# A change to a kernel

A Trainium2 kernel in Tile. Each change is traced through the code before it is run; then its result is given, and at the end why.

## The inputs

From the reference program:

~~~python
D_MODEL = 2048
BATCH = 1
SEQ = 256
DEPTH = 1
N_MIXERS = 4
GROUP_WIDTH = D_MODEL // N_MIXERS
GDN_HEADS = 4
GDN_HEAD_DIM = GROUP_WIDTH // GDN_HEADS
MLSTM_HEADS = 4
MLSTM_HEAD_DIM = GROUP_WIDTH // MLSTM_HEADS
RGLRU_BLOCKS = 4
RGLRU_BLOCK_DIM = GROUP_WIDTH // RGLRU_BLOCKS
RGLRU_C = 8.0
RWKV_HEAD_DIM = 64
RWKV_HEADS = GROUP_WIDTH // RWKV_HEAD_DIM
RWKV_DECAY_LORA = 64
RWKV_A_LORA = 64
RWKV_GATE_LORA = 128
CONV_WIDTH = 4
CHUNK = 64
FFN_HIDDEN = -(-8 * D_MODEL // (3 * 256)) * 256
NORM_EPS = 1e-6
RWKV_LN_EPS = 64e-5
GDN_COLS = 4 * GROUP_WIDTH + 2 * GDN_HEADS
MLSTM_COLS = 4 * GROUP_WIDTH + 2 * MLSTM_HEADS
RGLRU_COLS = 2 * GROUP_WIDTH
RWKV_COLS = 3 * GROUP_WIDTH + RWKV_DECAY_LORA + RWKV_A_LORA + RWKV_GATE_LORA
IN_COLS = GDN_COLS + MLSTM_COLS + RGLRU_COLS + RWKV_COLS
MIXER_SPLITS = [GDN_COLS, GDN_COLS + MLSTM_COLS, GDN_COLS + MLSTM_COLS + RGLRU_COLS]
_first_inputs = first_inputs
_narrow_inputs = first_inputs
MEM_LEN = 256
def setup_inputs(seed=0):
    out = dict(first_inputs(seed))
    for name, value in second_inputs(seed + 1).items():
        if name != "x":
            out[name + "_2"] = value
    return out
def setup_inputs(seed=0):
    import zlib
    import numpy as np
    out = dict(_drawn_inputs(seed))
    spreads = {}
    factors = {'mem_2': 8.0,
     'norm_in_g_2': 8.0,
     'norm_mem_g_2': 8.0,
     'w_in_2': 8.0,
     'w_mem_kv_2': 8.0,
     'w_proj_a_2': 8.0,
     'w_proj_b_2': 8.0,
     'w_proj_m_2': 8.0,
     'w_out_2': 8.0}
    for name, (base, spread) in spreads.items():
        noise = np.random.default_rng([zlib.crc32(name.encode()), seed]).standard_normal(out[name].shape)
        drawn = base * np.exp(spread * noise) if base else spread * noise
        out[name] = __import__('jax').numpy.asarray(drawn.astype(out[name].dtype))
    for name, factor in factors.items():
        out[name] = (out[name] * factor).astype(out[name].dtype)
    return out
~~~

## The kernel

This version passes the check below. Parts that the changes do not touch are left out, as marked.

~~~python
import math
from contextlib import ExitStack
import numpy as np
import concourse.bacc as _bacc
import concourse.bass as bass
import concourse.tile as tile
from concourse import mybir
from concourse.bass_utils import run_bass_kernel_spmd
F32 = mybir.dt.float32
F32R = mybir.dt.float32r
AF = mybir.ActivationFunctionType
OP = mybir.AluOpType
AX = mybir.AxisListType
P = 128
S = 256
D = 2048
KT = D // P
SLAB = 256
# ... lines 19 to 24 left out
VECS = [
# ... lines 26 to 31 left out
VOFF = {}
_n = 0
for _name, _w in VECS:
    VOFF[_name] = _n
    _n += _w
NVEC = _n
ROWS = [
# ... lines 39 to 47 left out
def _constants():
# ... lines 49 to 55 left out
    for m in (1, 2, 4, 8, 16, 32, 64):
        cols = np.array([c for c in range(P) if (c // m) % 2 == 1])[None, :]
# ... lines 58 to 75 left out
def _late_constants():
    half = 64
# ... lines 78 to 83 left out
    for step, window in ((1, 10 ** 6), (1, 128), (4, 512), (16, 2048)):
        for dt_, in ((0,), (P,), (0,)):
            delta = t + dt_ - s
            ok = (delta >= 0) & (delta <= window) & (delta % step == 0)
            parts.append(np.where(ok, 0.0, NEG))
    return np.ascontiguousarray(np.concatenate(parts, axis=1).astype(np.float32))
LATE = _late_constants()
class Net:
    def __init__(self, ctx, tc, I, O, dbg=None):
        self.tc, self.nc, self.I, self.O, self.dbg = tc, tc.nc, I, O, dbg
        tp = lambda **k: ctx.enter_context(tc.tile_pool(**k))
        self.cp = tp(name="const", bufs=1)
# ... lines 96 to 102 stand in the diff
        self.bg = []
        self.rate = 3
        self.uid = 0
    def name(self, s):
        self.uid += 1
        return f"{s}_{self.uid}"
    def T(self, s="t"):
# ... lines 110 to 115 stand in the diff
        return self.hp.tile([P, 512], F32R, tag="split", name=self.name(s))
    def M(self, s="m"):
        return self.pm.tile([P, 512], F32, tag="m", name=self.name(s))
    def sm(self, shape, s="s"):
        n = self.name(s)
        return self.sp.tile([P] + shape, F32, tag=n, name=n)
    def bc(self, s):
        return self.sp.tile([P, S], F32, tag="bc", bufs=3, name=self.name(s))
# ... lines 124 to 126 left out
    def v(self, k, i):
        o = VOFF[k] + i
        return self.vec[:, o:o + 1]
    def row(self, k):
        o = ROFF[k]
        if o >= 144:
            h = self.H(k)
            self.nc.gpsimd.dma_start(h, self.I["rowp"][:, o:o + 512])
            return h
        return self.rowp[:, o:o + dict(ROWS)[k]]
    def step(self, n=1):
        for _ in range(n):
# ... lines 139 to 144 left out
    def drain(self):
        while self.bg:
            self.step()
# ... lines 148 to 163 left out
    def pieces(self, src, kt):
        nc = self.nc
# ... lines 166 to 172 stand in the diff
                hi = self.wp.tile([P, 4, SLAB], F32R, tag="hi", name=self.name("hi"))
                lo = self.wp.tile([P, 4, SLAB], F32R, tag="lo", name=self.name("lo"))
                nc.scalar.activation(hi[:, :g], raw[:, g0:g0 + g], AF.Copy)
                nc.vector.tensor_sub(lo[:, :g], raw[:, g0:g0 + g], hi[:, :g].bitcast(F32))
                yield k0 + g0, g, hi, lo
            k0 += kp
    def slab(self, src, xs, mode, evac):
        nc = self.nc
        kt = len(xs)
        acc = [self.pa.tile([P, 512], F32, tag="acc", name=self.name("acc")) for _ in range(2)]
        for k0, g, hi, lo in self.pieces(src, kt):
            for kk in range(g):
                k = k0 + kk
                first, last = k == 0, k == kt - 1
                for j in range(2):
                    cs = slice(j * P, (j + 1) * P)
                    if mode == "ws":
                        nc.tensor.matmul(acc[j], hi[:, kk, cs], xs[k], start=first, stop=False)
                        nc.tensor.matmul(acc[j][:, :S], lo[:, kk, cs], xs[k][:, :S], start=False, stop=last)
                    else:
                        a = acc[j][:, :SLAB]
                        nc.tensor.matmul(a, xs[k][:, cs], hi[:, kk], start=first, stop=False)
                        nc.tensor.matmul(a, xs[k][:, cs], lo[:, kk], start=False, stop=False)
                        nc.tensor.matmul(a, xs[k][:, S + j * P:S + (j + 1) * P], hi[:, kk], start=False, stop=last)
            self.step(self.rate)
# ... lines 198 to 206 stand in the diff
        nc = self.nc
        nc.scalar.activation(xs[:, :S], src, AF.Copy, scale=g)
        nc.vector.scalar_tensor_tensor(xs[:, S:], src, g, xs[:, :S].bitcast(F32), op0=OP.mult, op1=OP.subtract)
    def split(self, h, src):
        nc = self.nc
        nc.scalar.activation(h[:, :S], src, AF.Copy)
        nc.vector.tensor_sub(h[:, S:], src, h[:, :S].bitcast(F32))
    def add_sq(self, acc, src, first, scale=1.0):
        nc = self.nc
        if first:
# ... lines 217 to 226 left out
    def rsqrt(self, out, src, scale, eps="eps"):
        self.nc.scalar.activation(out, src, AF.Sqrt, bias=self.c(eps), scale=scale)
        self.nc.vector.reciprocal(out, out)
    def row_bcast(self, col, out):
        m = self.M("rb")
        for t in range(2):
            self.mm(m[:, t * P:(t + 1) * P], col[:, t:t + 1].to_broadcast([P, P]), self.c("ident"))
        self.nc.vector.tensor_copy(out, m[:, :S])
    def rms(self, acc):
        col = self.sm([2], "rcol")
        self.rsqrt(col, self.sum_cols(acc), 1.0 / D)
# ... lines 238 to 240 left out
    def load(self):
        nc, I = self.nc, self.I
# ... lines 243 to 257 stand in the diff
        self.omm = self.sm([14], "omm")
        nc.vector.tensor_scalar(self.omm, self.vec[:, o:o + 14], -1.0, 1.0, op0=OP.mult, op1=OP.add)
# ... lines 260 to 265 stand in the diff
        gw = self.gw.rearrange("p (k n) -> p k n", n=16)
        nc.scalar.activation(gh, gw, AF.Copy)
        nc.vector.tensor_sub(gl, gw, gh.bitcast(F32))
        sq = self.T2("xsq")
        m = self.M("gates")
        for k in range(KT):
            self.split_of(self.xs[k], self.xT[k], self.v("attn_norm", k))
            self.add_sq(sq, self.xT[k], k == 0)
        for t in range(2):
            a = m[:, t * 16:(t + 1) * 16]
            for k in range(KT):
                xh = self.xs[k][:, t * P:(t + 1) * P]
                xl = self.xs[k][:, S + t * P:S + (t + 1) * P]
                nc.tensor.matmul(a, xh, gh[:, k], start=k == 0, stop=False)
# ... lines 280 to 285 stand in the diff
        bc = lambda k: self.row(k).unsqueeze(1).to_broadcast([P, 2, 4])
        z = self.sm([20], "z")
        za, zf, zl = (z[:, i:i + 8].rearrange("p (a b) -> p a b", b=4) for i in (0, 8)), None, z[:, 16:20]
        za, zf = za
        nc.vector.tensor_tensor(za, g[:, :, 0:4], bc("gdn_dt_bias"), op=OP.add)
        nc.vector.scalar_tensor_tensor(zf, g[:, :, 12:16], -1.0, bc("mlstm_b_f"), op0=OP.mult, op1=OP.subtract)
        o = VOFF["rglru_lambda"]
        nc.vector.tensor_scalar(zl, self.vec[:, o:o + 4], -1.0, None, op0=OP.mult)
        sp = self.softplus(z, 20)
        ea = self.sm([4], "ea")
        nc.scalar.activation(ea, self.row("gdn_a_log"), AF.Exp)
        self.g_gdn = self.sm([2, 4], "ggdn")
        nc.vector.scalar_tensor_tensor(self.g_gdn, sp[:, 0:8].rearrange("p (a b) -> p a b", b=4), -1.0,
                                       ea.unsqueeze(1).to_broadcast([P, 2, 4]), op0=OP.mult, op1=OP.mult)
# ... lines 300 to 310 stand in the diff
        nc = self.nc
        a, u, s, s2, p = (self.sm([n], "sp") for _ in range(5))
        nc.scalar.activation(a, z, AF.Abs)
        nc.scalar.activation(u, a, AF.Exp, scale=-1.0)
        nc.vector.tensor_scalar(s, u, 2.0, None, op0=OP.add)
# ... lines 316 to 319 left out
        for d in (15, 13, 11, 9, 7, 5, 3, 1):
            nc.vector.tensor_tensor(p, p, s2, op=OP.mult)
            nc.vector.tensor_scalar(p, p, 2.0 / d, None, op0=OP.add)
        nc.vector.tensor_tensor(p, p, s, op=OP.mult)
        nc.vector.scalar_tensor_tensor(p, z, 0.0, p, op0=OP.max, op1=OP.add)
        return p
    def u_evac(self, store, i0, pad):
# ... lines 327 to 333 stand in the diff
                nc.vector.tensor_tensor(u[:, pad:pad + S], e, self.rbc, op=OP.mult)
                store[i0 + j] = u
        return evac
    def conv(self, u, name, ntile, i, bias=None):
# ... lines 338 to 340 left out
        if bias is None:
            nc.scalar.activation(y, u[:, 0:S], AF.Copy, scale=w(0))
# ... lines 343 to 358 left out
    def inverse(self, N, top, out, slot):
# ... lines 360 to 362 left out
        first = lambda ap, m: ap.rearrange("p a (q h m) -> p a q h m", h=2, m=m)[:, :, :, 0, :]
        pk = lambda ap, m: ap.rearrange("p a (q m) -> p a q m", m=m)
        mask = lambda m: self.c(f"lv{m}").rearrange("p (q m) -> p q m", m=m).unsqueeze(1)
        A, V, T = (four(self.H(n)) for n in "AVT")
# ... lines 367 to 403 left out
    def rwkv(self, u, mix):
        nc, I = self.nc, self.I
# ... lines 406 to 410 left out
        nc.gpsimd.dma_start(w2[:64, :], I["rwkv_w2"])
        nc.gpsimd.dma_start(a2[64:, :], I["rwkv_a2"])
# ... lines 413 to 435 stand in the diff
        kkr = []
        ks = []
        for c in range(4):
            k = shifted(4 + c)
            ks.append(k)
            kr = self.T2("kr")
            nc.vector.tensor_scalar(kr, k, self.v("rwkv_k_k", c), None, op0=OP.mult)
            sq = self.T2("ksq")
            nc.scalar.activation(sq, kr, AF.Square)
            for t in range(2):
                self.mm(mk[:, t * 8 + 2 * c:t * 8 + 2 * c + 2], sq[:, t * P:(t + 1) * P], self.c("hsel"))
            kkr.append(kr)
            yield
        self.rsqrt(kn, mk[:, :16].rearrange("p (a b) -> p a b", a=2), 1.0)
        kx = []
        for t in range(2):
            h = self.H("kx")
# ... lines 453 to 468 stand in the diff
            nc.gpsimd.memset(p[:, :, 0:1], 1.0)
# ... lines 470 to 493 stand in the diff
                for par in range(2):
                    dst = bk.rearrange("p (a b) q s -> p a b q s", b=2)[:, :, par, w if par == 0 else 1 - w]
                    s4 = lambda ap: ap.rearrange("p (a b s) -> p a b s", b=2, s=64)[:, :, par]
                    nc.vector.tensor_tensor(dst, s4(src), s4(pi), op=OP.mult)
            BK.append(bk)
            r = shifted(c)
            rk = self.T2("rk")
# ... lines 501 to 516 stand in the diff
        yout = []
        for t in range(2):
# ... lines 519 to 523 left out
            nc.scalar.activation(Vt, m, AF.Copy)
            for par in range(2):
                uv = self.H("UV")
                ub = slice(64 * par, 64 * par + 64)
                vb = slice(64 - 64 * par, 128 - 64 * par)
# ... lines 529 to 615 left out
            sq = self.H("ysq")
# ... lines 617 to 622 left out
            mg = self.M("g")
# ... lines 624 to 633 left out
    def gdn(self, u, zt, mix):
# ... lines 635 to 637 left out
        b4 = lambda col: col.unsqueeze(2).to_broadcast([P, 4, P])
        mg = self.M("G")
# ... lines 640 to 643 left out
        E = []
# ... lines 645 to 657 left out
        eG = self.sm([4], "eG")
        nc.scalar.activation(eG, Gc[:, 1], AF.Exp)
        kd = self.sm([4], "kd")
        nc.vector.tensor_tensor(kd, glast, Gc[:, 0], op=OP.subtract)
        nc.scalar.activation(kd, kd, AF.Exp)
        yield
        mn = self.M("qn")
        q, k = [], []
# ... lines 666 to 680 stand in the diff
        fk = self.sm([2, 4], "fk")
        nc.vector.tensor_tensor(fk, rk, self.beta, op=OP.mult)
        nc.vector.tensor_tensor(kd, kd, rk[:, 0], op=OP.mult)
        rG = self.sm([4], "rG")
        nc.vector.scalar_tensor_tensor(rG, eG, -1.0, fk[:, 1], op0=OP.mult, op1=OP.mult)
        yield
        bv = []
        vs = []
# ... lines 689 to 695 stand in the diff
            m = f4(self.M("v"))
# ... lines 697 to 703 stand in the diff
        m = f4(self.M("kd"))
        for h in range(4):
            self.tr(m[:, h], k[h][:, C(0)])
        kdt = f4(self.H("kdt"))
        nc.vector.tensor_tensor(kdt, m, b4(kd), op=OP.mult)
        yield
        inv, at, invs = [None, None], [], []
        for t in range(2):
# ... lines 712 to 714 left out
            kb = f4(self.H("kb"))
# ... lines 716 to 726 left out
            A = f4(self.H("attn"))
# ... lines 728 to 736 left out
        for t in range(2):
# ... lines 738 to 767 left out
            if t == 1:
                nc.vector.tensor_tensor(o, o, mo, op=OP.add)
                nc.vector.tensor_tensor(o, o, b4(rq[:, t]), op=OP.mult)
            else:
                nc.vector.tensor_tensor(o, mo, b4(rq[:, t]), op=OP.mult)
            sq = f4(self.H("osq"))
            nc.scalar.activation(sq, o, AF.Square)
            ss = self.sm([4], "oss")
# ... lines 776 to 782 stand in the diff
        self.back(yout, mix, 0)
        yield
    def mlstm(self, u, vt, ot, mix):
# ... lines 786 to 788 left out
        b4 = lambda col: col.unsqueeze(2).to_broadcast([P, 4, P])
# ... lines 790 to 801 left out
        for pair in range(2):
# ... lines 803 to 808 left out
            for hh in range(2):
# ... lines 810 to 814 left out
                cb.append(cm)
            yield
        em = self.sm([2, 4], "em")
        nc.vector.tensor_tensor(em, mc[:, :8].rearrange("p (a b) -> p a b", a=2), Bc, op=OP.add)
        nc.scalar.activation(em, em, AF.Exp, scale=-1.0)
        Ws = []
        for h in range(4):
            w = self.H("W")
            nc.vector.tensor_scalar(w[:, :S], cb[h], ec[:, 0, h:h + 1], 0.0, op0=OP.subtract, op1=OP.max)
# ... lines 824 to 830 stand in the diff
        qk = []
# ... lines 832 to 838 stand in the diff
        for h in range(4):
            m = self.M("S")
# ... lines 841 to 855 left out
        for t in range(2):
# ... lines 857 to 866 left out
            sq = self.H("hsq")
# ... lines 868 to 877 left out
    def rglru(self, u, mix):
        nc, I = self.nc, self.I
        wa, wx = self.H("wa"), self.H("wx")
        nc.gpsimd.dma_start(wa, I["rglru_w_a"])
        nc.gpsimd.dma_start(wx, I["rglru_w_x"])
        yield
        st = []
        for n in range(4):
            x = self.conv(u[n], "rglru_conv", 4, n, bias=self.v("rglru_conv_b", n))
            u[n] = None
            m = self.M("ri")
# ... lines 889 to 904 stand in the diff
            yield
# ... lines 906 to 912 stand in the diff
        for n in range(4):
            g = self.T2("ge")
# ... lines 915 to 921 left out
    def memory(self):
        nc, I = self.nc, self.I
        sq = self.T2("msq")
        for k in range(KT):
            t = self.T2("mem")
            nc.gpsimd.dma_start(t, I["memT"][:, k * S:(k + 1) * S])
            self.split_of(self.xs[k], t, self.v("norm_mem_g_2", k))
            self.add_sq(sq, t, k == 0)
        self.mcol, self.mbc = self.rms(sq)
        self.mk = [None] * 8
        self.mv = [[None] * 4, [None] * 4]
        def ev_k(j0):
# ... lines 934 to 947 stand in the diff
        for s in range(4):
            self.slab(I["w_mem"][s], self.xs, "ws", ev_k(2 * s))
        for s in range(4):
            self.slab(I["w_mem"][4 + s], self.xs, "as", ev_v(s))
    def residual(self, src, hs, after=None):
        nc = self.nc
# ... lines 954 to 960 stand in the diff
                    if after:
                        after(k)
            return evac
        for s in range(8):
            self.slab(src[s], hs, "ws", ev(s))
    def block1(self):
        nc, I = self.nc, self.I
        mix = [None] * 16
        w = I["w_in"]
# ... lines 970 to 974 left out
        self.bg.append(self.rwkv(ur, mix))
        ug = [None] * 12
        for s in range(6):
            self.slab(w[7 + s], self.xs, "ws", self.u_evac(ug, 2 * s, 3))
        def tok(dst, func):
            def make(s):
                def evac(acc):
                    for t in range(2):
                        nc.scalar.activation(dst[t][:, s * SLAB:(s + 1) * SLAB], acc[t][:, :SLAB], func,
# ... lines 984 to 992 stand in the diff
            self.slab(w[15 + s], self.xs, "ws", self.u_evac(um, 2 * s, 3))
        vt = [self.H("vm") for _ in range(2)]
        ot = [self.H("om") for _ in range(2)]
# ... lines 996 to 1002 stand in the diff
            self.slab(w[23 + s], self.xs, "ws", self.u_evac(ul, 2 * s, 3 if s < 2 else 0))
        self.bg.append(self.rglru(ul, mix))
        if "nomem" not in (self.dbg or ""):
            self.memory()
        self.drain()
        if self.dbg and "mix" in self.dbg:
            for k in range(16):
                t = self.T2("dbg")
# ... lines 1011 to 1016 stand in the diff
            self.add_sq(sq, self.xT[k], k == 0)
        self.residual(I["w_out"], mix, after)
        if self.dbg and "x1" in self.dbg:
            for k in range(16):
                nc.sync.dma_start(self.O["dx1"][k * P:(k + 1) * P], self.xT[k])
        self.ffn(sq)
    def ffn(self, sq):
        nc, I = self.nc, self.I
        _, rbc = self.rms(sq)
# ... lines 1026 to 1035 left out
        for half in range(2):
# ... lines 1037 to 1065 left out
        self.rbc2 = self.bc("rbc2")
        self.row_bcast(self.rcol2, self.rbc2)
        r1b = self.bc("r1b")
        self.row_bcast(r1, r1b)
        for k in range(KT):
            nc.vector.scalar_tensor_tensor(self.xT[k], self.xT[k], self.v("final_norm", k), r1b, op0=OP.mult, op1=OP.mult)
    def rope_evac(self, dst, i0):
        nc = self.nc
        def evac(acc):
            for j in range(2):
                e = self.total(acc[j])
                o = self.T2("ro")
                t = self.T2("rt")
                nc.vector.tensor_tensor(o, e, self.cosr, op=OP.mult)
                nc.vector.tensor_tensor(t[:64], e[64:], self.sinr[64:], op=OP.mult)
                nc.vector.tensor_tensor(t[64:], e[:64], self.sinr[:64], op=OP.mult)
                nc.vector.tensor_tensor(o, o, t, op=OP.add)
                dst[i0 + j] = o
        return evac
    def row_evac(self, dst, i0, func=None):
        nc = self.nc
        def evac(acc):
            for j in range(2):
                e = self.total(acc[j])
                nc.vector.tensor_tensor(e, e, self.rbc2, op=OP.mult)
                if func is not None:
                    nc.scalar.activation(e, e, func)
                dst[i0 + j] = e
        return evac
    def tok_evac(self, dst, j0):
        nc = self.nc
        def evac(acc):
            for t in range(2):
                o = self.T2("v")
                nc.scalar.activation(o, acc[t][:, :SLAB], AF.Copy, scale=self.rcol2[:, t:t + 1])
                dst[t][j0] = o
        return evac
    def probs(self, p, blocks, scale, m):
        nc = self.nc
        l = []
        for t, cs in enumerate(blocks):
# ... lines 1107 to 1109 left out
            nc.vector.tensor_scalar(nm, mx, -scale, None, op0=OP.mult)
# ... lines 1111 to 1114 left out
    def mem_attn(self, qm, zm, ym):
        nc = self.nc
        C = lambda t: slice(t * P, (t + 1) * P)
        for h in range(4):
# ... lines 1119 to 1135 left out
            nc.scalar.activation(pt, m, AF.Copy)
            yield
            m = self.M("o")
            for d in range(2):
                for s in range(2):
                    self.mm(m[:, d * S:(d + 1) * S], self.mv[s][h][:, C(d)], pt[:, s * S:(s + 1) * S], s == 0, s == 1)
            yield
            for d in range(2):
                y = self.T2("y")
                nc.vector.tensor_tensor(y, m[:, d * S:(d + 1) * S], zm[2 * h + d], op=OP.mult)
                hh = self.HR("ym")
                self.split(hh, y)
                ym[2 * h + d] = hh
                zm[2 * h + d] = qm[2 * h + d] = self.mk[2 * h + d] = None
            for t in range(2):
                self.mv[t][h] = None
            yield
    def head_scores(self, q, k, mask):
# ... lines 1154 to 1159 left out
        nc.vector.tensor_tensor(p[:, :384], m[:, :384], mask, op=OP.add)
        return p
    def transposed(self, p):
        m = self.M("PT")
        for b in range(3):
            self.tr(m[:, b * P:(b + 1) * P], p[:, b * P:(b + 1) * P])
        pt = self.H("PT")
        self.nc.scalar.activation(pt[:, :384], m[:, :384], AF.Copy)
        return pt
    def attn(self, groups, heads, z, y):
        nc = self.nc
        scale = P ** -0.5
        blocks = [slice(0, P), slice(P, 384)]
        for h in range(heads):
            ps, st = [], []
            for q, k, v, mask in groups:
                p = self.head_scores(q[h], k[h], mask)
                q[h] = k[h] = None
                ps.append(p)
                yield
                st.append(self.probs(p, blocks, scale, None))
# ... lines 1181 to 1207 left out
            n = len(groups)
            for g, (q, k, v, mask) in enumerate(groups):
                vs = slice((h % 2) * P, (h % 2) * P + P)
                self.mm(m[:, :S], v[0][h // 2][:, vs], pts[g][:, :S], g == 0, False)
                self.mm(m[:, P:S], v[1][h // 2][:, vs], pts[g][:, S:384], False, g == n - 1)
            yield
            t = self.T2("y")
            nc.vector.tensor_tensor(t, m[:, :S], z[h], op=OP.mult)
            z[h] = None
            hh = self.HR("y")
            self.split(hh, t)
            y[h] = hh
            yield
    def block2(self):
        nc, I = self.nc, self.I
        w = I["w_in_2"]
        late = [self.H("late") for _ in range(4)]
        tab = self.H("tab")
        nc.gpsimd.dma_start(tab, I["late"][:, :512])
        for g in range(4):
            nc.gpsimd.dma_start(late[g][:, :384], I["late"][:, 512 + g * 384:512 + (g + 1) * 384])
        rb = self.rbc2.unsqueeze(1).to_broadcast([P, 2, S])
# ... lines 1230 to 1232 left out
        mask = [late[g][:, :384] for g in range(4)]
        S_ = lambda s, mode, ev: self.slab(w[s], self.xs, mode, ev)
# ... lines 1235 to 1240 left out
        qa, ka, za, ya = ([None] * 8 for _ in range(4))
        va = [[None] * 4, [None] * 4]
        for s in range(4):
            S_(s, "ws", self.rope_evac(qa, 2 * s))
        for s in range(4):
            S_(4 + s, "ws", self.rope_evac(ka, 2 * s))
        for s in range(4):
            S_(8 + s, "as", self.tok_evac(va, s))
        for s in range(4):
            S_(12 + s, "ws", self.row_evac(za, 2 * s, AF.Silu))
        self.drain()
        self.bg.append(self.attn([(qa, ka, va, mask[0])], 8, za, ya))
        qb, kb = [None] * 12, [None] * 12
        vb = [[None] * 6, [None] * 6]
        zb, yb = [None] * 4, [None] * 4
        for s in range(6):
            S_(16 + s, "ws", self.rope_evac(qb, 2 * s))
        for s in range(6):
            S_(22 + s, "ws", self.rope_evac(kb, 2 * s))
        self.drain()
        for s in range(6):
            S_(28 + s, "as", self.tok_evac(vb, s))
        for s in range(2):
            S_(34 + s, "ws", self.row_evac(zb, 2 * s, AF.Silu))
        groups = [(qb[4 * g:4 * g + 4], kb[4 * g:4 * g + 4], [vb[t][2 * g:2 * g + 2] for t in range(2)], mask[1 + g])
                  for g in range(3)]
        qb = kb = vb = None
        self.bg.append(self.attn(groups, 4, zb, yb))
        merged = [None] * 16
        def branch(gs, src, y, first, last):
            for s in range(8):
                sg = [None, None]
                S_(gs + s, "ws", self.row_evac(sg, 0, AF.Sigmoid))
                def evac(acc):
                    for j in range(2):
                        k = 2 * s + j
                        e = self.total(acc[j])
                        nc.vector.tensor_tensor(e, e, sg[j], op=OP.mult)
                        if not first:
                            nc.vector.tensor_tensor(e, e, merged[k], op=OP.add)
                        if last:
                            h = self.HR("mg")
                            self.split(h, e)
                            e = h
                        merged[k] = e
                self.slab(src[s], y, "ws", evac)
        branch(60, I["w_pm"], ym, True, False)
        ym = None
        branch(44, I["w_pa"], ya, False, False)
        ya = None
        self.drain()
        branch(52, I["w_pb"], yb, False, True)
        sq = self.T2("fsq")
# ... lines 1294 to 1296 left out
        _, rbc = self.rms(sq)
# ... lines 1298 to 1301 left out
def body(tc, I, O, dbg=None):
# ... lines 1303 to 1314 left out
def _lay(d):
# ... lines 1316 to 1322 left out
    cols = [(r, r + 1792), (0, 2048), (g, g + 2048), (m, m + 1024)]
# ... lines 1324 to 1342 left out
    vec = [a[k].reshape(n, P).T for k, n in VECS]
    out["vec"] = np.ascontiguousarray(np.concatenate(vec, axis=1))
    row = np.concatenate([a[k].reshape(-1) for k, n in ROWS])
# ... lines 1346 to 1349 left out
def kernel(**inputs):
    arrays = _lay(inputs)
    nc = _bacc.Bacc("TRN2", target_bir_lowering=False, num_devices=1)
    I = {k: nc.dram_tensor(f"in_{k}_dram", v.shape, mybir.dt.from_np(v.dtype), kind="ExternalInput").ap()
# ... lines 1354 to 1360 left out
~~~

## The check

Each version is built for the chip and then run in the instruction-level simulator with its race detector on. The run must end, and the outputs must be finite and agree with the reference within bounds. A version can fail by a data race, a semaphore race, a deadlock, NaN or inf, wrong values, a read of memory that it has not written, or a refusal by the build. The simulator fills memory that was never written with NaN and refuses most reads of bytes that still belong to an earlier tile. Tile gives a tile its slot at its first write; tiles of one tag take their slots in the order in which the code first writes them, while other ready work may be reordered; a deadlock over slots is found when the kernel is built. The race detector takes semaphore waits and drains, with what follows from them, as order. Queue order serves between TensorE's matmuls and transposes, except in the row-tile case below; on another engine it does not order a compute instruction's write after an earlier compute instruction's read, whatever the distance. It also counts as data races, when nothing orders them, two engines on one PSUM bank and 32-partition quadrant, reads included; two matmuls from different row tiles of one tiling mode into one bank and quadrant; and two Pool instructions in which different Q7 cores both read or both write the same 16 partitions, the cores being counted from each operand's start partition. A wait on an engine's compute instruction covers its earlier compute instructions. Most reads of SBUF or PSUM bytes last written under another tensor's name are refused, padding included.

## Change 1, to the kernel above

~~~diff
--- before.py
+++ after.py
@@ -96,7 +96,9 @@
         self.xp = tp(name="resid", bufs=1)
         self.wp = tp(name="weights", bufs=3)
         self.hp = tp(name="split", bufs=28)
-        self.hq = tp(name="heap", bufs=40)
+        self.hq = tp(name="heap", bufs=28)
+        self.uq = tp(name="cols", bufs=28)
+        self.ep = tp(name="evac", bufs=6)
         self.sp = tp(name="small", bufs=1)
         self.pa = tp(name="acc", bufs=4, space=bass.MemoryType.PSUM)
         self.pm = tp(name="mix", bufs=4, space=bass.MemoryType.PSUM)
@@ -110,6 +112,12 @@
         return self.hq.tile([P, 260], F32, tag="heap", name=self.name(s))
     def T2(self, s="t"):
         return self.T(s)[:, :S]
+    def U(self, s="u"):
+        return self.uq.tile([P, 260], F32, tag="cols", name=self.name(s))
+    def U2(self, s="u"):
+        return self.U(s)[:, :S]
+    def E(self, s="e"):
+        return self.ep.tile([P, S], F32, tag="evac", name=self.name(s))
     def H(self, s="h"):
         return self.hp.tile([P, 512], F32, tag="split", name=self.name(s))
     def HR(self, s="h"):
@@ -166,7 +174,7 @@
         k0 = 0
         while k0 < kt:
             kp = min(8, kt - k0)
-            raw = self.wp.tile([P, 8, SLAB], F32, tag="raw", name=self.name("raw"))
+            raw = self.wp.tile([P, 8, SLAB], F32, tag="raw", bufs=2, name=self.name("raw"))
             nc.sync.dma_start(raw[:, :kp], src[:, k0 * SLAB:(k0 + kp) * SLAB].rearrange("p (k n) -> p k n", n=SLAB))
             for g0 in range(0, kp, 4):
                 g = min(4, kp - g0)
@@ -198,9 +206,9 @@
         evac(acc)
     def total(self, acc):
         nc = self.nc
-        e1 = self.T2("e1")
+        e1 = self.E("e1")
         nc.scalar.activation(e1, acc[:, S:], AF.Copy)
-        e = self.T2("e")
+        e = self.E("e")
         nc.vector.tensor_add(e, acc[:, :S], e1)
         return e
     def split_of(self, xs, src, g):
@@ -243,15 +251,19 @@
         self.cst = self.cp.tile([P, CONST.shape[1]], F32, name="cst")
         self.vec = self.cp.tile([P, NVEC], F32, name="vec")
         self.rowp = self.cp.tile([P, 144], F32, name="rowp")
-        self.xT = [self.xp.tile([P, S], F32, name=f"x{k}") for k in range(KT)]
         self.xs = [self.xp.tile([P, 512], F32R, name=f"xs{k}") for k in range(KT)]
         nc.gpsimd.dma_start(self.vec, I["vec"])
-        for k in range(KT):
-            (nc.scalar if k % 2 else nc.gpsimd).dma_start(self.xT[k], I["xT"][:, k * S:(k + 1) * S])
+        self.load_x()
         self.gw = self.T2("gw")
         nc.sync.dma_start(self.gw, I["w_gates"])
         nc.gpsimd.dma_start(self.cst, I["cst"])
         nc.gpsimd.dma_start(self.rowp, I["rowp"][:, :144])
+    def load_x(self):
+        self.xT = []
+        for k in range(KT):
+            t = self.T2("x")
+            (self.nc.scalar if k % 2 else self.nc.gpsimd).dma_start(t, self.I["xT"][:, k * S:(k + 1) * S])
+            self.xT.append(t)
     def consts(self):
         nc = self.nc
         o = VOFF["rwkv_mu"]
@@ -260,6 +272,19 @@
         o = VOFF["rwkv_k_a"]
         self.oka = self.sm([4], "oka")
         nc.vector.tensor_scalar(self.oka, self.vec[:, o:o + 4], -1.0, 1.0, op0=OP.mult, op1=OP.add)
+        self.half = {}
+        for k, n in (("rwkv_w0", 4), ("rwkv_a0", 4), ("rglru_b_a", 4), ("rglru_b_x", 4)):
+            o = VOFF[k]
+            self.half[k] = self.sm([n], "half")
+            nc.vector.tensor_scalar(self.half[k], self.vec[:, o:o + n], 0.5, None, op0=OP.mult)
+        self.nhalf = self.sm([P], "nhalf")
+        nc.vector.tensor_scalar(self.nhalf, self.row("gdn_norm"), 0.5, None, op0=OP.mult)
+    def sigmoid(self, out, src, scale=0.5, bias=0.0):
+        self.nc.scalar.activation(out, src, AF.Tanh, scale=scale, bias=bias)
+        self.nc.vector.tensor_scalar(out, out, 0.5, 0.5, op0=OP.mult, op1=OP.add)
+    def silu2(self, y, tmp):
+        self.nc.scalar.activation(tmp, y, AF.Tanh, scale=0.5)
+        self.nc.vector.scalar_tensor_tensor(y, tmp, 1.0, y, op0=OP.add, op1=OP.mult)
     def gates(self):
         nc = self.nc
         gh, gl = (self.hq.tile([P, KT, 16], F32R, tag="heap", name=n) for n in ("gh", "gl"))
@@ -280,6 +305,9 @@
                 nc.tensor.matmul(a, xh, gl[:, k], start=False, stop=False)
                 nc.tensor.matmul(a, xl, gh[:, k], start=False, stop=k == KT - 1)
         self.rcol, self.rbc = self.rms(sq)
+        self.xT = None
+        self.hcol = self.sm([2], "hcol")
+        nc.vector.tensor_scalar(self.hcol, self.rcol, 0.5, None, op0=OP.mult)
         g = self.sm([2, 16], "gate")
         for t in range(2):
             nc.vector.tensor_scalar(g[:, t], m[:, t * 16:(t + 1) * 16], self.rcol[:, t:t + 1], None, op0=OP.mult)
@@ -300,11 +328,13 @@
         self.lf = self.sm([2, 4], "lf")
         nc.vector.tensor_scalar(self.lf, sp[:, 8:16].rearrange("p (a b) -> p a b", b=4), -1.0, None, op0=OP.mult)
         self.c_lru = self.sm([4], "clru")
-        nc.vector.tensor_scalar(self.c_lru, sp[:, 16:20], -8.0, None, op0=OP.mult)
+        nc.vector.tensor_scalar(self.c_lru, sp[:, 16:20], -4.0, None, op0=OP.mult)
         self.nc_lru = self.sm([4], "nclru")
-        nc.vector.tensor_scalar(self.nc_lru, sp[:, 16:20], 8.0, None, op0=OP.mult)
+        nc.vector.tensor_scalar(self.nc_lru, sp[:, 16:20], 4.0, None, op0=OP.mult)
         self.beta = self.sm([2, 4], "beta")
-        nc.scalar.activation(self.beta, g[:, :, 4:8], AF.Sigmoid)
+        self.sigmoid(self.beta, g[:, :, 4:8])
+        self.hbeta = self.sm([2, 4], "hbeta")
+        nc.vector.tensor_scalar(self.hbeta, self.beta, 0.5, None, op0=OP.mult)
         self.ig = self.sm([2, 4], "ig")
         nc.vector.tensor_tensor(self.ig, g[:, :, 8:12], bc("mlstm_b_i"), op=OP.add)
     def softplus(self, z, n):
@@ -327,7 +357,7 @@
         nc = self.nc
         def evac(acc):
             for j in range(2):
-                u = self.T("u")
+                u = self.U("u")
                 if pad:
                     nc.gpsimd.memset(u[:, :pad], 0.0)
                 e = self.total(acc[j])
@@ -413,23 +443,20 @@
         nc.gpsimd.dma_start(g2, I["rwkv_g2"])
         yield
         def shifted(i):
-            t = self.T2("sh")
+            t = self.E("sh")
             nc.scalar.activation(t, u[i][:, 1:1 + S], AF.Copy, scale=self.omm[:, i:i + 1])
-            o = self.T2("um")
-            nc.vector.scalar_tensor_tensor(o, u[i][:, 0:S], self.v("rwkv_mu", i), t, op0=OP.mult, op1=OP.add)
+            o = u[i][:, :S]
+            nc.vector.scalar_tensor_tensor(o, o, self.v("rwkv_mu", i), t, op0=OP.mult, op1=OP.add)
             u[i] = None
             return o
-        wa = shifted(12)
-        wat = self.T2("wat")
-        nc.scalar.activation(wat[:64], wa[:64], AF.Tanh)
-        nc.vector.tensor_copy(wat[64:], wa[64:])
-        gl = shifted(13)
-        sgl = self.T2("sgl")
-        nc.scalar.activation(sgl, gl, AF.Sigmoid)
+        wat = shifted(12)
+        nc.scalar.activation(wat[:64], wat[:64], AF.Tanh)
+        sgl = shifted(13)
+        self.sigmoid(sgl, sgl)
         yield
         csel = lambda c: slice(c * P, (c + 1) * P)
         v4 = lambda ap: ap.rearrange("p (c s) -> p c s", s=64)
-        BK, Pp, At, Rt = [], [], [], []
+        BK, At, Rt = [], [], []
         kn = self.sm([2, 8], "kn")
         bon = self.sm([2, 8], "bon")
         mk = self.M("kn")
@@ -453,16 +480,16 @@
             nc.scalar.activation(h.rearrange("p (h d) -> p h d", h=8), kn[:, t].unsqueeze(2).to_broadcast([P, 8, 64]), AF.Copy)
             kx.append(h)
         yield
-        rs = []
         mb = self.M("bon")
+        pc = self.sm([4, 4], "pc")
         for c in range(4):
             m = self.M("wa")
             self.mm(m[:, :S], w2[:, csel(c)], wat)
             self.mm(m[:, S:], a2[:, csel(c)], wat)
             sw = self.T2("sw")
-            nc.scalar.activation(sw, m[:, :S], AF.Sigmoid, bias=self.v("rwkv_w0", c))
+            self.sigmoid(sw, m[:, :S], bias=self.half["rwkv_w0"][:, c:c + 1])
             a = self.T2("a")
-            nc.scalar.activation(a, m[:, S:], AF.Sigmoid, bias=self.v("rwkv_a0", c))
+            self.sigmoid(a, m[:, S:], bias=self.half["rwkv_a0"][:, c:c + 1])
             cs = self.T2("cs")
             nc.vector.tensor_tensor_scan(cs, self.c("reset"), sw, 0.0, op0=OP.mult, op1=OP.add)
             p = self.T("P").rearrange("p (c s) -> p c s", s=65)
@@ -470,24 +497,20 @@
             nc.scalar.activation(p[:, :, 1:], v4(cs), AF.Exp, scale=-DEC)
             pi = self.T2("Pi")
             nc.scalar.activation(pi, cs, AF.Exp, scale=DEC)
-            Pp.append(p)
-            yield
-            k = ks[c]
+            nc.gpsimd.tensor_copy(pc[:, :, c:c + 1], p[:, :, 64:65])
+            yield
+            k2 = ks[c]
             mr = self.M("kb")
             for t in range(2):
                 self.mm(mr[:, t * P:(t + 1) * P], kx[t][:, csel(c)], self.c("ident"))
-            kk = self.T2("kk")
-            nc.vector.tensor_tensor(kk, kkr[c], mr[:, :S], op=OP.mult)
-            kkr[c] = None
-            at = self.T2("At")
-            nc.vector.scalar_tensor_tensor(v4(at), v4(kk), -1.0, Pp[c][:, :, :64], op0=OP.mult, op1=OP.mult)
-            At.append(at)
+            kk = kkr[c]
+            nc.vector.tensor_tensor(kk, kk, mr[:, :S], op=OP.mult)
             b = self.T2("b")
             nc.vector.tensor_tensor(b, kk, a, op=OP.mult)
-            f = self.T2("f")
-            nc.vector.tensor_scalar(f, a, self.v("rwkv_k_a", c), self.oka[:, c:c + 1], op0=OP.mult, op1=OP.add)
-            k2 = self.T2("k2")
-            nc.vector.tensor_tensor(k2, k, f, op=OP.mult)
+            nc.vector.scalar_tensor_tensor(v4(kk), v4(kk), -1.0, p[:, :, :64], op0=OP.mult, op1=OP.mult)
+            At.append(kk)
+            nc.vector.tensor_scalar(a, a, self.v("rwkv_k_a", c), self.oka[:, c:c + 1], op0=OP.mult, op1=OP.add)
+            nc.vector.tensor_tensor(k2, k2, a, op=OP.mult)
             ks[c] = None
             bk = self.H("BK").rearrange("p (c q s) -> p c q s", q=2, s=64)
             for w, src in ((0, b), (1, k2)):
@@ -501,16 +524,10 @@
             nc.vector.scalar_tensor_tensor(rk, r, self.v("rwkv_r_k", c), k2, op0=OP.mult, op1=OP.mult)
             for t in range(2):
                 self.mm(mb[:, t * 8 + 2 * c:t * 8 + 2 * c + 2], rk[:, t * P:(t + 1) * P], self.c("hsel"))
-            rt = self.T2("Rt")
-            nc.vector.tensor_tensor(v4(rt), v4(r), Pp[c][:, :, 1:], op=OP.mult)
-            Rt.append(rt)
+            nc.vector.tensor_tensor(v4(r), v4(r), p[:, :, 1:], op=OP.mult)
+            Rt.append(r)
             yield
         nc.vector.tensor_copy(bon, mb[:, :16].rearrange("p (a b) -> p a b", a=2))
-        pc = self.sm([4, 4], "pc")
-        for c in range(4):
-            nc.gpsimd.tensor_copy(pc[:, :, c:c + 1], Pp[c][:, :, 64:65])
-            Pp[c] = None
-        yield
         vs = [shifted(8 + c) for c in range(4)]
         yield
         M0 = None
@@ -666,15 +683,16 @@
         for i in range(8):
             y = self.conv(u[i], "gdn_conv", 12, i)
             u[i] = None
-            nc.scalar.activation(y, y, AF.Silu)
-            sq = self.T2("sq")
+            sq = self.E("sq")
+            self.silu2(y, sq)
             nc.scalar.activation(sq, y, AF.Square)
             for t in range(2):
                 self.mm(mn[:, t * 8 + i:t * 8 + i + 1], sq[:, C(t)], self.c("ones")[:, :1])
             (q if i < 4 else k).append(y)
             yield
         rn = self.sm([2, 8], "rn")
-        self.rsqrt(rn, mn[:, :16].rearrange("p (a b) -> p a b", a=2), 1.0)
+        self.rsqrt(rn, mn[:, :16].rearrange("p (a b) -> p a b", a=2), 0.25)
+        nc.vector.tensor_scalar(rn, rn, 0.5, None, op0=OP.mult)
         rq = self.sm([2, 4], "rq")
         nc.vector.tensor_scalar(rq, rn[:, :, :4], P ** -0.5, None, op0=OP.mult)
         rk = rn[:, :, 4:]
@@ -689,7 +707,7 @@
         for i in range(4):
             y = self.conv(u[8 + i], "gdn_conv", 12, 8 + i)
             u[8 + i] = None
-            nc.scalar.activation(y, y, AF.Silu)
+            self.silu2(y, self.E("th"))
             vs.append(y)
             yield
         for t in range(2):
@@ -697,7 +715,7 @@
             for h in range(4):
                 self.tr(m[:, h], vs[h][:, C(t)])
             b = f4(self.H("bv"))
-            nc.vector.tensor_tensor(b, m, b4(self.beta[:, t]), op=OP.mult)
+            nc.vector.tensor_tensor(b, m, b4(self.hbeta[:, t]), op=OP.mult)
             bv.append(b)
             yield
         vs = None
@@ -776,7 +794,7 @@
             nc.vector.tensor_reduce(ss, sq, axis=AX.X, op=OP.add)
             self.rsqrt(ss, ss, 1.0 / P)
             nc.vector.tensor_tensor(o, o, b4(ss), op=OP.mult)
-            nc.vector.tensor_tensor(o, o, self.row("gdn_norm").unsqueeze(1).to_broadcast([P, 4, P]), op=OP.mult)
+            nc.vector.tensor_tensor(o, o, self.nhalf.unsqueeze(1).to_broadcast([P, 4, P]), op=OP.mult)
             nc.vector.tensor_tensor(o, o, f4(zt[t]), op=OP.mult)
             yout.append(o.rearrange("p a b -> p (a b)"))
             yield
@@ -824,7 +842,7 @@
             nc.vector.tensor_scalar(w[:, S:S + P], cb[h][:, P:], ec[:, 1, h:h + 1], 0.0, op0=OP.subtract, op1=OP.max)
             nc.scalar.activation(w[:, :384], w[:, :384], AF.Exp, scale=-1.0)
             o = COFF["tri"][0]
-            nc.vector.scalar_tensor_tensor(w[:, :384], w[:, :384], P ** -0.5, self.cst[:, o:o + 384], op0=OP.mult, op1=OP.mult)
+            nc.vector.scalar_tensor_tensor(w[:, :384], w[:, :384], 0.25 * P ** -0.5, self.cst[:, o:o + 384], op0=OP.mult, op1=OP.mult)
             cb[h] = None
             Ws.append(w)
             yield
@@ -832,7 +850,7 @@
         for i in range(8):
             y = self.conv(u[i], "mlstm_conv", 8, i)
             u[i] = None
-            nc.scalar.activation(y, y, AF.Silu)
+            self.silu2(y, self.E("th"))
             qk.append(y)
             yield
         md = self.M("den")
@@ -889,16 +907,16 @@
             self.mm(m[:, :S], wa[:, n * P:(n + 1) * P], x)
             self.mm(m[:, S:], wx[:, n * P:(n + 1) * P], x)
             r, i = self.T2("r"), self.T2("i")
-            nc.scalar.activation(r, m[:, :S], AF.Sigmoid, bias=self.v("rglru_b_a", n))
-            nc.scalar.activation(i, m[:, S:], AF.Sigmoid, bias=self.v("rglru_b_x", n))
-            nc.vector.tensor_tensor(i, i, x, op=OP.mult)
+            nc.scalar.activation(r, m[:, :S], AF.Tanh, bias=self.half["rglru_b_a"][:, n:n + 1], scale=0.5)
+            nc.scalar.activation(i, m[:, S:], AF.Tanh, bias=self.half["rglru_b_x"][:, n:n + 1], scale=0.5)
+            nc.vector.scalar_tensor_tensor(i, i, 1.0, x, op0=OP.add, op1=OP.mult)
             st.append((r, i))
             yield
         for n in range(4):
             r, i = st[n]
             a, t = self.T2("a"), self.T2("th")
-            nc.scalar.activation(a, r, AF.Exp, scale=self.c_lru[:, n:n + 1])
-            nc.scalar.activation(t, r, AF.Tanh, scale=self.nc_lru[:, n:n + 1])
+            nc.scalar.activation(a, r, AF.Exp, scale=self.c_lru[:, n:n + 1], bias=self.c_lru[:, n:n + 1])
+            nc.scalar.activation(t, r, AF.Tanh, scale=self.nc_lru[:, n:n + 1], bias=self.nc_lru[:, n:n + 1])
             nc.scalar.activation(r, a, AF.Square)
             nc.vector.scalar_tensor_tensor(t, r, 1.0, t, op0=OP.add, op1=OP.mult)
             st[n] = (a, i, t)
@@ -906,7 +924,7 @@
         for n in range(4):
             a, i, t = st[n]
             nc.scalar.activation(t, t, AF.Sqrt)
-            nc.vector.tensor_tensor(i, i, t, op=OP.mult)
+            nc.vector.scalar_tensor_tensor(i, i, 0.5, t, op0=OP.mult, op1=OP.mult)
             nc.vector.tensor_tensor_scan(t, a, i, 0.0, op0=OP.mult, op1=OP.add)
             st[n] = t
             yield
@@ -934,14 +952,14 @@
             def evac(acc):
                 for j in range(2):
                     e = self.total(acc[j])
-                    o = self.T2("mk")
+                    o = self.U2("mk")
                     nc.vector.tensor_tensor(o, e, self.mbc, op=OP.mult)
                     self.mk[j0 + j] = o
             return evac
         def ev_v(j0):
             def evac(acc):
                 for t in range(2):
-                    o = self.T2("mv")
+                    o = self.U2("mv")
                     nc.scalar.activation(o, acc[t][:, :SLAB], AF.Copy, scale=self.mcol[:, t:t + 1])
                     self.mv[t][j0] = o
             return evac
@@ -954,7 +972,7 @@
         def ev(s):
             def evac(acc):
                 for j in range(2):
-                    e1 = self.T2("e1")
+                    e1 = self.E("e1")
                     k = 2 * s + j
                     nc.vector.tensor_tensor(e1, acc[j][:, S:], self.xT[k], op=OP.add)
                     nc.vector.tensor_tensor(self.xT[k], acc[j][:, :S], e1, op=OP.add)
@@ -984,9 +1002,23 @@
                                              scale=self.rcol[:, t:t + 1])
                 return evac
             return make
+        def tok_z(s):
+            def evac(acc):
+                for t in range(2):
+                    z = zt[t][:, s * SLAB:(s + 1) * SLAB]
+                    th = self.E("th")
+                    nc.scalar.activation(th, acc[t][:, :SLAB], AF.Tanh, scale=self.hcol[:, t:t + 1])
+                    nc.scalar.activation(z, acc[t][:, :SLAB], AF.Copy, scale=self.rcol[:, t:t + 1])
+                    nc.vector.scalar_tensor_tensor(z, th, 1.0, z, op0=OP.add, op1=OP.mult)
+            return evac
+        def tok_o(s):
+            def evac(acc):
+                for t in range(2):
+                    self.sigmoid(ot[t][:, s * SLAB:(s + 1) * SLAB], acc[t][:, :SLAB], scale=self.hcol[:, t:t + 1])
+            return evac
         zt = [self.H("z") for _ in range(2)]
         for s in range(2):
-            self.slab(w[13 + s], self.xs, "as", tok(zt, AF.Silu)(s))
+            self.slab(w[13 + s], self.xs, "as", tok_z(s))
         self.bg.append(self.gdn(ug, zt, mix))
         um = [None] * 8
         for s in range(4):
@@ -996,7 +1028,7 @@
         for s in range(2):
             self.slab(w[19 + s], self.xs, "as", tok(vt, AF.Copy)(s))
         for s in range(2):
-            self.slab(w[21 + s], self.xs, "as", tok(ot, AF.Sigmoid)(s))
+            self.slab(w[21 + s], self.xs, "as", tok_o(s))
         self.bg.append(self.mlstm(um, vt, ot, mix))
         ul = [None] * 8
         for s in range(4):
@@ -1011,6 +1043,7 @@
                 nc.vector.tensor_tensor(t, mix[k][:, :S].bitcast(F32), mix[k][:, S:].bitcast(F32), op=OP.add)
                 nc.sync.dma_start(self.O["dmix"][k * P:(k + 1) * P], t)
             return
+        self.load_x()
         sq = self.T2("x1sq")
         def after(k):
             self.split_of(self.xs[k], self.xT[k], self.v("ffn_norm", k))
~~~

### Trace

1. Hunks in diff order.
 - Pools: `heap` 40 to 28 slots, new `cols` (28) and `evac` (6).
 - New helpers `U`, `U2`, `E`; `E` is `[P, S]` F32, tag "evac".
 - `raw` gets `bufs=2` (pool default 3).
 - `total`: `e1` and the returned `e` move from heap to `evac`.
 - `load`: the 16 `x{k}` tiles leave `resid`; `load_x` takes them from heap.
 - `consts`: `half`, `nhalf`, and helpers `sigmoid` and `silu2` through Tanh.
 - `gates`: `self.xT = None`, `hcol`, factors 8 to 4, `hbeta`.
 - `u_evac`: `u` goes to `cols`.
 - `rwkv`: `shifted` works in place on `u[i]`; `Pp`, `kk`, `f`, `k2` and `Rt` are merged; `pc` is filled inside the loop.
 - `gdn`, `mlstm`, `rglru`: Sigmoid and Silu become Tanh forms with factors of one half.
 - `memory`: `mk`, `mv` go to `cols`. `residual`: `e1` goes to `evac`.
 - `block1`: `tok_z`, `tok_o`, and a second `load_x()`.

2. Space, per partition, SBUF padded to 32 bytes. A heap tile is 260 x 4 = 1040, so 1056 padded. Heap before: 40 x 1056 = 42240. Heap plus cols after: 56 x 1056 = 59136, up 16896. `evac` adds 6 x 1024 = 6144. `raw` loses one buffer of 8 x 256 x 4 = 8192, and `x{k}` loses 16 x 1024 = 16384. `nhalf` adds 512; `half` (4 x 32), `hcol` and `hbeta` add 192. Net: 16896 + 6144 + 704 - 24576 = -832 bytes. No refusal for space.

3. Algebra of the Tanh forms. sigmoid(x) = 0.5 tanh(x/2) + 0.5 is what `sigmoid` writes, and its bias is taken from `self.half`, which is halved. `silu2` gives y(1 + tanh(y/2)), twice silu.
 In `gdn`, the squared norm is four times larger; `rsqrt(..., 0.25)` restores the true norm, and `rn * 0.5` removes the doubling of q and k. v is halved by `hbeta`, z by `nhalf`. In `mlstm`, q and k are both doubled and `0.25 * P ** -0.5` cancels that.
 In `rglru`, r = (1 + tanh)/2, so -8 sp r = -4 sp tanh - 4 sp, which is scale and bias both `c_lru`. `i` is doubled and gets `0.5` later. The values close.

4. In-place `shifted`: does the write destroy an operand? `t` is first read from `u[i][:, 1:1 + S]`; the second instruction has `o = u[i][:, :S]` as both first input and output, at identical addresses. Scale and offset do not shift, so there is no partial overlap. `kk` is read by `b` before it is overwritten with At, and `a` is read by `b` before it becomes f. `pc` is copied from `p[:, :, 64:65]` after the Exp that fills `p[:, :, 1:]`. These hold.

5. Operands: the new bias columns are `[P, 1]` F32 in SBUF; `silu2` takes SBUF inputs on full partitions; `tok_z` and `tok_o` have ScalarE read PSUM and VectorE work in SBUF. `pc` on GpSimd is SBUF to SBUF, so the Trainium skill's PSUM rule is respected. `hcol` is written in `gates`, before the slabs whose evacuations read it.

6. Initial heap use in block1: 16 `x` tiles + `gw` + `gh` + `gl` + `xsq` = 20 of 28, plus the short-lived `sq` tiles of `add_sq`, and these 16 `x` tiles are not read again after `gates`. No cycle there from the printed lines.

7. Six slots for `evac`: which callers of `total` keep its result for long? `u_evac` reads `e` at once into `u`. `rope_evac` copies to `o` in heap. `ev_k` copies to `mk`. But `row_evac`, untouched by the diff, has `e = self.total(acc[j])` and `dst[i0 + j] = e`: it stores the evac tile itself. `branch` likewise ends with `merged[k] = e`.

8. `za` first: four slabs of two `row_evac` tiles keep eight evac tiles, each with an `e1` beside it. Their readers, `z[h]` in `attn`, come later in the code, but `attn` head 0 does not use evac itself, so reordered ready work might release a slot in time. This place alone does not settle the matter.

9. `branch(60, I["w_pm"], ym, True, False)`, trips by hand. For s = 0, `row_evac(sg, 0, AF.Sigmoid)` takes `e1`, `e`, `e1`, `e`; two stay live as `sg[0]`, `sg[1]`. The inner `evac` then takes `e1`, `e` for j = 0, and `e` becomes `merged[0]`; likewise `merged[1]`. `first` is True and `last` False, so there is no `HR` copy: the evac tile stays.
 After s = 0 the live set of this branch's own tiles is {merged 0, 1}. After s = 1 it is four. For s = 2: `sg[0]` takes `e1` and `e`, occupying six; its `e1` frees, leaving five; `sg[1]` needs `e1` (six) and then `e` (seventh). There is no free slot. By the end, s = 7, sixteen `merged` tiles would have to live together in six slots.

10. Can reordering release one? The only later access to `merged[0]` is `nc.vector.tensor_tensor(e, e, merged[k], op=OP.add)` in `branch(44, ...)`. Its `e` comes from `total`, tag "evac", written in the code after every evac tile of the first branch. Tiles of one tag are first written in code order, so that `e` cannot get its slot before the stuck seventh tile does. The stuck tile waits for a release that waits on tiles behind it: a closed cycle, found when the kernel is built. In the passing code these tiles came from the 40-slot heap.

11. A second pressure point: after `load_x()` the residual `xT` also lives in heap, 16 of 28. If block2 reads it at its end (those lines are left out), only 12 remain while `qa`, `ka`, `va` want 24 heap tiles. This could stop the build earlier, with the same kind of failure.

12. Ranking. The arithmetic, operands and space close; no unordered access was found. The `merged` cycle in tag "evac" rests on printed lines and holds on every schedule, so slot allocation is forecast to deadlock at build, before any value is produced. The remaining doubt is only the unseen lines that call block2.

Verdict before the run: it deadlocks (chance of passing: 3 in 100).

### Result

The version deadlocked.

~~~text
DeadlockException: Deadlock detected!
Tile acc_2783_15903 (needed by I-15911, InstMatmult from kernel.py::202) is waiting for a slot of tag 'acc' of pool 'acc' (bufs=4); all of that tag's slots are held by acc_2755_15659, acc_2756_15660, acc_2769_15781, acc_2770_15782.
Tile hi_2793_15993 (needed by I-15995, InstActivation from kernel.py::183) is waiting for a slot of tag 'hi' of pool 'weights' (bufs=3); all of that tag's slots are held by hi_2786_15907, hi_2788_15935, hi_2791_15965.
Tile raw_2804_16085 (needed by I-16086, InstDMACopy from kernel.py::178) is waiting for a slot of tag 'raw' of pool 'weights' (bufs=2); all of that tag's slots are held by raw_2790_15963, raw_2799_16027.
Tile rt_2734_15548 (needed by I-15550, InstTensorTensor from kernel.py::1113) is waiting for a slot of tag 'heap' of pool 'heap' (bufs=28); all of that tag's slots are held by ro_2591_14844, ro_2629_15007, ro_2633_15017, ro_2649_15113, ro_2653_15123, ro_2669_15219, ro_2673_15229, ro_2693_15335, ro_2709_15431, ro_2713_15441, ro_2729_15537, ro_2733_15547, x_1160_6356, x_1161_6358, x_1162_6360, x_1163_6362, x_1164_6364, x_1165_6366, x_1166_6368, x_1167_6370, x_1168_6372, x_1169_6374, x_1170_6376, x_1171_6378, x_1172_6380, x_1173_6382, x_1174_6384, x_1175_6386.
If the tiles on a line above must be live at the same time, raise bufs= for their tag or give some of them another tag.
  line 1389, in kernel: with tile.TileContext(nc) as tc:
~~~

## Trying a fix

Step 11 found it: at `rt_2734` the 28 `heap` slots hold 16 `x` and 12 `ro` tiles; the `acc`, `hi` and `raw` waits follow. Sharing the 56 slots of `heap` and `cols` leaves 40 beside `x`. Steps 9 and 10's `evac` cycle is mended too.

~~~diff
--- before.py
+++ after.py
@@ -97,6 +97,5 @@
         self.wp = tp(name="weights", bufs=3)
         self.hp = tp(name="split", bufs=28)
-        self.hq = tp(name="heap", bufs=28)
-        self.uq = tp(name="cols", bufs=28)
+        self.hq = tp(name="heap", bufs=56)
         self.ep = tp(name="evac", bufs=6)
         self.sp = tp(name="small", bufs=1)
@@ -114,5 +113,5 @@
         return self.T(s)[:, :S]
     def U(self, s="u"):
-        return self.uq.tile([P, 260], F32, tag="cols", name=self.name(s))
+        return self.hq.tile([P, 260], F32, tag="heap", name=self.name(s))
     def U2(self, s="u"):
         return self.U(s)[:, :S]
@@ -1121,8 +1120,9 @@
             for j in range(2):
                 e = self.total(acc[j])
-                nc.vector.tensor_tensor(e, e, self.rbc2, op=OP.mult)
+                o = self.T2("re")
+                nc.vector.tensor_tensor(o, e, self.rbc2, op=OP.mult)
                 if func is not None:
-                    nc.scalar.activation(e, e, func)
-                dst[i0 + j] = e
+                    nc.scalar.activation(o, o, func)
+                dst[i0 + j] = o
         return evac
     def tok_evac(self, dst, j0):
@@ -1309,12 +1309,13 @@
                         k = 2 * s + j
                         e = self.total(acc[j])
-                        nc.vector.tensor_tensor(e, e, sg[j], op=OP.mult)
+                        o = e if last else self.T2("mo")
+                        nc.vector.tensor_tensor(o, e, sg[j], op=OP.mult)
                         if not first:
-                            nc.vector.tensor_tensor(e, e, merged[k], op=OP.add)
+                            nc.vector.tensor_tensor(o, o, merged[k], op=OP.add)
                         if last:
                             h = self.HR("mg")
-                            self.split(h, e)
-                            e = h
-                        merged[k] = e
+                            self.split(h, o)
+                            o = h
+                        merged[k] = o
                 self.slab(src[s], y, "ws", evac)
         branch(60, I["w_pm"], ym, True, False)
~~~

Space stays the same: 56 slots of 1056 bytes. After the second `load_x`, 40 slots remain beside the 16 `x` tiles, as in the passing kernel, and `total` no longer draws on them. The fullest printed point, `qb`, `kb`, `vb` and `zb`, wants 40. The six `evac` slots now hold neither the kept results of `row_evac` nor the `merged` tiles. Remaining risks are the single tag order in block1, left-out lines that keep a result of `total`, and a value fault behind the deadlock. Chance of passing: 80 in 100.

The patched version passed the check.

The pass confirms that 56 shared slots and `evac` slots free of the kept `row_evac` results and the `merged` tiles let the build order every instruction, and that the values hold; the patched version was not run on a chip. The patch cures the fault for the check. It gives up the separate `cols` pool, so `U` now draws the same tag as `T`. No run tested the pool hunk or the `row_evac` and `merged` hunks alone, so the need for each is not proven.

## Why change 1 failed

The deciding rule, from the code and the message: tiles of one tag share its `bufs` slots and are first written in code order, so a tile that finds no free slot also holds back the later tiles of its tag. Before the change the residual lay in `resid`, outside `heap`, and all 40 heap slots were left to block2. The change brought the residual into a smaller `heap`, while the free `cols` slots could not serve `rope_evac`.

On a chip. The build stops while the instructions are being ordered, so no program exists and nothing reaches a chip.

The trace in hindsight. The outcome was reached with the wrong cause ranked first. Step 11 holds the real one, which the message confirms; it rested on left-out lines for how long `xT` lives.

Step 12 is false in resting the forecast on "The `merged` cycle in tag "evac"": the stop was in `heap`, at `rope_evac`, before `branch`.

The `merged` count of steps 9 and 10 stands on recount (4 + 2, one freed, then a seventh), but no run reached it with those tiles in `evac`. The patched version moves `merged`, where it is kept in F32, and the results of `row_evac` to `heap`. Step 8's doubt about `za` stays open for the same reason. Step 2's sum of -832 bytes recounts correctly.

To carry over. When a change moves long-lived tiles into a tag that other phases use, or lowers that tag's `bufs`, count for every later phase, untouched ones included, the tiles live at once plus the next scratch tile. Start with the earliest phase in code order.
